# A change to a kernel

A Trainium2 kernel in raw Bass. Each change is traced through the code before it is run; then its result is given, and at the end why.

## The inputs

From the reference program:

~~~python
D_MODEL = 2048
BATCH = 1
SEQ = 512
DEPTH = 1
PLE_DIM = 256
ATT_HEADS = 16
ATT_HD = 64
ATT_W = ATT_HEADS * ATT_HD
ROT_DIM = ATT_HD // 4
ROPE_THETA = 500000.0
DILATION_CFG = ((128, 1), (512, 4), (2048, 16))
HG_HEADS = 8
HG_DK = 128
HG_DV = 128
HG_W = HG_HEADS * HG_DV
HG_F = HG_HEADS * HG_DK
HG_CHUNK = 64
MIX_W = ATT_W + HG_W
SPLITS = (ATT_W, ATT_W, ATT_W, ATT_W,
          HG_F, HG_F, HG_F, HG_W, HG_W)
IN_W = sum(SPLITS)
SPLIT_IDX = [int(i) for i in np.cumsum(SPLITS)[:-1]]
EPS = 1e-6
NEG = -1e30
DEPTH_2 = 2
HEAD_DIM = 128
RET_HEADS = 6
RET_W = RET_HEADS * HEAD_DIM
RET_CHUNK = 128
DIFF_HEADS = 4
DIFF_QK = HEAD_DIM // 2
DIFF_W = DIFF_HEADS * HEAD_DIM
Q_BLOCK = 128
LRU_W = 768
LRU_BLOCKS = 8
LRU_BW = LRU_W // LRU_BLOCKS
CONV_W = 4
LRU_C = 8.0
D_MIX = RET_W + DIFF_W + LRU_W
SPLIT_SIZES = (RET_W, RET_W, RET_W, RET_W,
               DIFF_W, DIFF_W, DIFF_W, DIFF_W,
               LRU_W, LRU_W)
D_IN = sum(SPLIT_SIZES)
def setup_inputs(seed=0):
    out = dict(first_inputs(seed))
    for name, value in second_inputs(seed + 1).items():
        if name != "x":
            out[name + "_2"] = value
    return out
def setup_inputs(seed=0):
    import zlib
    import numpy as np
    out = dict(_drawn_inputs(seed))
    spreads = {}
    factors = {'lb_fwd': 8.0,
     'lb_bwd': 8.0,
     'diff_lambda_k1_2': 2.853,
     'diff_subln_g_2': 3.597,
     'lru_ba_2': 64.0,
     'lru_bx_2': 63.673,
     'lru_conv_b_2': 3.939}
    for name, (base, spread) in spreads.items():
        noise = np.random.default_rng([zlib.crc32(name.encode()), seed]).standard_normal(out[name].shape)
        drawn = base * np.exp(spread * noise) if base else spread * noise
        out[name] = __import__('jax').numpy.asarray(drawn.astype(out[name].dtype))
    for name, factor in factors.items():
        out[name] = (out[name] * factor).astype(out[name].dtype)
    return out
~~~

## The kernel

This version passes the check below. Parts that the changes do not touch are left out, as marked.

~~~python
import math
from contextlib import ExitStack
import numpy as np
import concourse.bass as bass
from concourse import mybir
F32 = mybir.dt.float32
F32R = mybir.dt.float32r
U8 = mybir.dt.uint8
I32 = mybir.dt.int32
ACT = mybir.ActivationFunctionType
ALU = mybir.AluOpType
AX = mybir.AxisListType
P = 128
S = 512
D = 2048
KT = D // P
EPS = 1e-6
NEG = -1e30
ROWS = 36
E_ROW = 16
X_ROW = 14
PRIMED = 1
# ... lines 23 to 27 left out
ATT_W, ATT_HD = 1024, 64
HG_HEADS = 8
PAIRS = 8
LAYERS = 2
RET_HEADS, DIF_HEADS, LRU_TILES = 6, 4, 6
CHUNK_DECAY = [math.exp(128 * math.log1p(-2.0 ** (-5.0 - h))) for h in range(RET_HEADS)]
LRU_BW = 96
T_PP, T_HGG, T_HG, T_ATT, T_OUT, T_PG, T_L2 = 0, 2, 10, 42, 74, 90, 106
R_LX, R_RET, R_DIF, R_LG, R_OUT, PER_LAYER = 0, 6, 30, 46, 52, 68
NT = T_L2 + LAYERS * PER_LAYER
G_PRE, G_POST, G_PLE, G_HG, LBF, LBB = 0, 16, 32, 48, 49, 65
PAR1 = 81
G2_PRE, G2_POST, G2_SUB, CONV_W, CONV_B, BA, BX, LAM = 0, 16, 32, 33, 57, 63, 69, 75
PAR2 = 81
C_INV, C_EPS, C_LAM = 0, 3, 4
CST = 8
# ... lines 44 to 58 left out
class Tile:
    def __init__(self, c, *terms):
        self.c, self.terms = c, terms
    def plus(self, n):
        return Tile(self.c + n, *self.terms)
    def times(self, k, add=0):
        v = self.c * k + add
        for m, i in self.terms:
            v = i * (m * k) + v
        return v
    def pair(self):
        v = self.c // 2
        for m, i in self.terms:
            v = i * (m // 2) + v
        return v
    @property
    def odd(self):
        return self.c % 2
def build(nc, wt, xT, pT, pos1, pos2, par1, par2, dlam, gw, cst, idn, masks, bias, dec, cmask, out):
    ctx = ExitStack()
    with ctx:
        sems = {}
        def sb(name, shape, dt=F32):
            return ctx.enter_context(nc.sbuf_tensor(name, shape, dt))
        def sem(name):
            if name not in sems:
                sems[name] = ctx.enter_context(nc.semaphore(name))
            return sems[name]
# ... lines 87 to 89 left out
        WH = sb("w_high", [P, KT, P], F32R)
        WL = sb("w_low", [P, KT, P], F32R)
        UH = sb("u_high", [P, KT, S], F32R)
        UL = sb("u_low", [P, KT, S], F32R)
        MIX = sb("mixed", [P, KT, S])
        W = sb("work", [P, ROWS, S])
        work_at = nc.sbuf_base - ROWS * S * 4
        XW = nc.alloc_sbuf_tensor_at("next_weights", [P, 16, S], F32R, offset=work_at + E_ROW * S * 4)
        XV = nc.alloc_sbuf_tensor_at("out_weights", [P, 8, S], F32R, offset=work_at + X_ROW * S * 4)
        MSK = sb("level_masks", [P, 8, P], U8)
        ONES = sb("ones", [P, P])
        IDN = sb("identity", [P, P])
        PR1 = sb("params_1", [P, PAR1])
        PR2 = sb("params_2", [P, LAYERS, PAR2])
        LB = sb("lower_bounds", [P, 4, 8])
        DL = sb("lambda_vectors", [P, LAYERS * 4, 64])
        CS = sb("constants", [P, CST])
        SM = sb("small", [P, 64])
# ... lines 108 to 110 left out
        Z = [ctx.enter_context(nc.psum_tensor(f"z{i}", [P, S], F32)) for i in range(2)]
        SC = [ctx.enter_context(nc.psum_tensor(f"scores{i}", [P, S], F32)) for i in range(2)]
        TP = [ctx.enter_context(nc.psum_tensor(f"turned{i}", [P, S], F32)) for i in range(2)]
        OB = ctx.enter_context(nc.psum_tensor("o_bank", [P, S], F32))
        VB = ctx.enter_context(nc.psum_tensor("v_bank", [P, S], F32))
        def row(r, n=1):
            return W[:, r, :] if n == 1 else W[:, r:r + n, :]
# ... lines 118 to 120 left out
        H = 0
        E = E_ROW
        SQ0, SQ1, ACC, RSTD = 32, 33, 34, 35
# ... lines 124 to 142 left out
        GW, XJ, XC = 9, 12, 16
        SPARE = {2: SC[0], 3: SC[1]}
        PG_BANK = {2: SC[0], 3: SC[1]}
        LX_BANK = {2: SC[0], 3: SC[1], 4: TP[0], 5: TP[1]}
        XHI, XLO = (0, 8), (4, 12)
        def four(r, buf=None):
# ... lines 149 to 154 stand in the diff
        ATT_BANKS = [TP[0], TP[1], OB, VB]
        block = ctx.enter_context(nc.Block())
        @block.sync
        def _(sp):
            def load(t):
                sp.dma_start(RAW[:, t.odd, :], wt[t.times(1)]).then_inc(sem("w_raw1" if t.odd else "w_raw0"), 16)
# ... lines 161 to 168 left out
            with sp.Fori(1, NT // 2) as g:
                for o in range(2):
                    t = Tile(o, (2, g))
                    sp.wait_ge(sem("l_ready"), t.times(4, -4))
# ... lines 173 to 188 left out
                        WH[:, 4 * q:4 * q + 4, :].bitcast(F32), ALU.subtract).then_inc(sem("l_ready"), 1)
# ... lines 190 to 194 left out
                        four(XHI[x] + q, buf).bitcast(F32), ALU.subtract).then_inc(sem("l_ready"), 1)
            def add_residual(tiles):
                pool.wait_ge(sem("x0_loaded"), 16)
                pool.wait_ge(sem("h_loaded"), LAYERS * 64 + 64)
# ... lines 199 to 202 left out
                        pool.tensor_tensor(W[:, m, :], W[:, m, :], MIX[:, m, :], ALU.add).then_inc(sem("h_new"), 1)
# ... lines 204 to 226 left out
        def _(pe):
            def quarter(t, q, gen=None, spare=None, behind=2):
                bank = Z[t.odd] if spare is None else spare
                if q == 0 and spare is None:
                    if t.c in (T_HGG, T_HGG + 1) and not t.terms:
                        pe.wait_ge(sem("e_out"), 16)
                    else:
                        pe.wait_ge(sem("z_free"), t.times(1, 1 - T_HGG - behind))
                pe.wait_ge(sem("l_ready"), t.times(4, q + 1))
                for k in range(4 * q, 4 * q + 4):
                    if gen is not None:
                        pe.wait_ge(sem("u_ready"), gen * 16 + k + 1)
                    for n, (w, u) in enumerate(((WH, UH), (WH, UL), (WL, UH))):
# ... lines 240 to 259 stand in the diff
                    pe.wait_ge(sem("z_free"), t.times(1, -T_HGG if block == 1 else -T_HGG - 1))
                if k % 4 == 0:
                    pe.wait_ge(sem("l_ready"), t.times(4, 4 + q + 1))
                pe.wait_ge(sem("u_ready"), gen * 16 + k + 1)
                c = slice((k - 4 * q) * P, (k - 4 * q + 1) * P)
                hi = [XV[:, XHI[0] + q, c], WH[:, k, :]]
                lo = [XV[:, XLO[0] + q, c], WL[:, k, :]]
# ... lines 267 to 270 left out
                if k % 4 == 3:
                    mm.then_inc(sem("w_free"), 2)
# ... lines 273 to 279 left out
            def sum_rows(src, bank, wait, done):
                pe.wait_ge(*wait)
                pe.matmul(bank[:], ONES[:], src, start=True, stop=True).then_inc(sem(done), 1)
            def sum_rows_last(n):
                pe.wait_ge(sem("sq_used"), PRIMED + n + 15)
                pe.matmul(OB[:], ONES[:], row(ACC), start=True, stop=False)
                pe.wait_ge(sem("sq_ready"), n + 16)
                pe.matmul(OB[:], ONES[:], row(SQ1), start=False, stop=True).then_inc(sem("sq_used"), 1)
# ... lines 288 to 316 left out
                    turn_v(row(VT), (sem("z_free"), j * 4 + (T_HG + 4 - T_HGG)), "hv_turned")
# ... lines 318 to 395 left out
                    turn_v(row(VTA), (sem("z_free"), T_L2 + l * PER_LAYER + R_RET + 4 * h + 3 - T_HGG), "rv_turned")
# ... lines 397 to 487 left out
            for m in range(KT):
                t, n = divmod(m, 8)
                if n % 2 == 0:
                    pe.wait_ge(sem("l_ready"), 4 * t + n // 2 + 1)
# ... lines 492 to 497 left out
                mm.then_inc(sem("w_free") if n % 2 else sem("e_even"), 1)
            for m in range(8):
                for q in range(4):
                    quarter(Tile(T_HGG + m), q, 0 if m == 0 else None, SPARE.get(m), 4 if m in (4, 5) else 2)
                if m == 2:
                    pe.wait_ge(sem("consts"), 16)
                    pe.wait_ge(sem("ones_set"), 1)
                    sum_rows(row(ACC), OB, (sem("sq_used"), PRIMED + 16), "ss_done")
            step(Tile(T_HG))
            with pe.Fori(1, HG_HEADS) as i:
                step(Tile(T_HG, (4, i)), work="hg", j=i - 1)
            step(Tile(T_ATT), work="hg", j=HG_HEADS - 1)
            step(Tile(T_ATT + 4), work="att", j=0, between={7: lambda: pe.wait_ge(sem("hg_done"), PRIMED + HG_HEADS)})
            with pe.Fori(2, PAIRS) as i:
                step(Tile(T_ATT, (4, i)), work="att", j=i - 1, late=i - 2)
# ... lines 513 to 534 stand in the diff
                        if m == 4 and q == 1:
                            sum_rows(row(ACC), OB, (sem("sq_used"), PRIMED + l * 32 + 64), "ss_done")
                step(Tile(T_L2 + R_RET, (PER_LAYER, l)), behind=(6, 6, 2, 2))
                for h in range(1, RET_HEADS + 1):
                    if h == 1:
                        pe.wait_ge(sem("gw_loaded"), l * 16 + 16)
# ... lines 541 to 552 left out
                last = l * DIF_HEADS + DIF_HEADS - 1
                for m in range(4, LRU_TILES):
                    for q in range(4):
                        quarter(Tile(T_L2 + R_LG + m, (PER_LAYER, l)), q)
                        if (m, q) == (4, 0):
                            dif_values(last, 2)
                            dif_turn(last, 3)
                        if (m, q) == (5, 0):
                            dif_values(last, 3)
                        if (m, q) == (5, 2):
# ... lines 563 to 573 stand in the diff
                n = t.plus(1)
                act.wait_ge(sem("w_raw1" if n.odd else "w_raw0"), n.pair() * 16 + 16)
                act.wait_ge(sem("w_free"), t.times(4, q + 1) if taken is None else taken)
                act.activation(WH[:, 4 * q:4 * q + 4, :],
                               RAW[:, n.odd, 512 * q:512 * q + 512].rearrange("p (k c) -> p k c", k=4),
                               ACT.Copy).then_inc(sem("h_ready"), 1)
            def high_apart(t, q, x, buf=None):
                act.wait_ge(sem("w_raw1" if t.odd else "w_raw0"), t.pair() * 16 + 16)
                act.activation(four(XHI[x] + q, buf),
                               RAW[:, t.odd, 512 * q:512 * q + 512].rearrange("p (k c) -> p k c", k=4),
                               ACT.Copy).then_inc(sem("h_ready"), 1)
            def copy(dst, src, done=None, **kw):
                i = act.activation(dst, src, ACT.Copy, **kw)
                if done:
                    i.then_inc(sem(done), 1)
            def inv_root(bank, dst, width, wait, done, out=None):
                act.wait_ge(*wait)
                act.activation(dst, bank[:], ACT.Ln, bias=CS[:, C_EPS:C_EPS + 1], scale=1.0 / width)
                act.drain()
                act.activation(dst if out is None else out, dst, ACT.Exp, scale=-0.5).then_inc(sem(done), 1)
# ... lines 594 to 655 left out
            def ret_work(j, p, load=None, b=None, cl=None):
                if p == 9:
                    if cl is not None:
                        act.wait_ge(sem("cl_ready"), cl)
                    for g in range(2):
                        act.wait_ge(sem("gate_done"), j * 2 + g + 1)
                        act.wait_ge(sem("scan_done"), PRIMED + j)
                        act.activation(row(LR + g), SC[g][:], ACT.Exp, bias=SM[:, 32 + 6 * g + b:33 + 6 * g + b],
                                       scale=-1.0).then_inc(sem("gate_read"), 1)
# ... lines 665 to 697 left out
            def dif_work(j, p, late=None):
                at = GROUPED
                if p in at["softmax"]:
                    a = at["softmax"][p]
                    w = (a + 1) * P
                    for hd in range(2):
# ... lines 704 to 706 left out
                        act.activation(row(PRB + hd)[:, 0:w], row(SMR + hd)[:, 0:w], ACT.Exp, bias=SM[:, hd:hd + 1],
                                       scale=-1.0, accum_out=SM[:, 2 + hd:3 + hd]).then_inc(sem("dexp_done"), 1)
# ... lines 709 to 719 left out
            def step(t, gate=None, gates=None, hg=None, work=None, j=None, apart=False, between={}, **kw):
                for p in range(16):
# ... lines 722 to 731 left out
                    if hg is not None and p in (3, 7, 11):
                        act.wait_ge(sem("sg_bounded"), hg * 3 + p // 4 + 1)
                        sigmoid(SE, "sg_exp")
                    if hg is not None and p == 15:
                        hg_copies(hg, 1)
                    if gate is not None and p == 15:
# ... lines 738 to 773 stand in the diff
                            high(tt, q)
                    act.wait_ge(sem("w_free"), tt.times(4, 4) if taken is None else taken)
                    act.wait_ge(sem("sq_used"), PRIMED + used)
                    bank = Z[s] if bank is None else bank
                    act.activation(row(SQ0 + s), bank[:], ACT.Square).then_inc(sem("sq_ready"), 1)
                    copy(MIX[:, m, :], bank[:], "z_free", scale=gain[:, bass.ds(m, 1)])
                for s in range(2):
                    one(t.plus(s), s, s, n, s == 0 or pair, taken=t.times(4, 8) if pair else None, bank=FIRST[1 if n == 16 else 2][s])
                    if loads:
                        loads[s]()
                for s in range(2):
                    one(t.plus(2 + s), 2 + s, s, n + s + 1, bank=None if s else OUT_BANK)
                with act.Fori(2, KT // 2 - 1) as i:
                    for s in range(2):
                        one(Tile(t.c + s, *t.terms, (2, i)), i * 2 + s, s, i * 2 + n + s - 1)
                one(t.plus(14), 14, 0, n + 13)
                if last == "three":
# ... lines 791 to 800 stand in the diff
                                  ).then_inc(sem(done), 16)
            act.dma_start(MIX[:, 14:16, :], pT.rearrange("k p t -> p k t")).then_inc(sem("p_loaded"), 16)
            act.dma_start(PR1[:], par1).then_inc(sem("cs_loaded"), 16)
            act.dma_start(CS[:], cst).then_inc(sem("cs_loaded"), 16)
            act.preload_act_table_set("natural_log_exp_and_others")
# ... lines 806 to 808 left out
            for q in range(4):
                act.wait_ge(sem(f"w_first{q}" if q < 3 else "w_raw0"), 16)
                act.activation(WH[:, 4 * q:4 * q + 4, :], RAW[:, 0, 512 * q:512 * q + 512].rearrange("p (k c) -> p k c", k=4),
                               ACT.Copy).then_inc(sem("h_ready"), 1)
# ... lines 813 to 818 left out
            for m in range(KT):
                if m % 2 == 0:
                    act.wait_ge(sem("e_even"), m // 2 + 1)
                else:
                    act.wait_ge(sem("w_free"), m // 2 + 1)
# ... lines 824 to 892 left out
            def next_output(q):
                high(Tile(T_OUT + 1), q, 4 * T_OUT + 2 * q + 2)
            step(Tile(T_OUT - 4), gate=PAIRS + 7, work="att", j=PAIRS - 2, late=PAIRS - 3, apart=True,
                 between={p: lambda q=q: operand_quarter(q) for p, q in ((13, 0), (14, 1), (15, 2))})
            step(None, work="att", j=PAIRS - 1, late=PAIRS - 2, at=LAST_PAIR, between={0: lambda: operand_quarter(3), 6: late_tile,
                 **{p: lambda q=q: next_output(q) for p, q in ((5, 0), (9, 1), (13, 2))}})
            act.wait_ge(sem("att_done"), PRIMED + PAIRS)
            copy(UH[:, 15, :], MIX[:, 15, :], "uh_ready")
            def layer_params(l):
                for n in range(2):
                    act.wait_ge(sem("lam_dot"), l + 1)
                    act.activation(SM[:, 10 + n:11 + n], SM[:, 8 + n:9 + n], ACT.Exp).then_inc(sem("lam_exp"), 1)
# ... lines 905 to 915 stand in the diff
                act.wait_ge(sem("w_free"), t.times(4, 4))
                act.activation(row(SQ0 + s), (Z[s] if bank is None else bank)[:], ACT.Exp, scale=-1.0).then_inc(sem("z_free"), 1)
            def pg_square(m, s, cnt):
                act.wait_ge(sem("pg_prod"), cnt)
                act.activation(row(SQ0 + s), MIX[:, m, :], ACT.Square).then_inc(sem("sq_ready"), 1)
                act.drain()
                copy(MIX[:, m, :], MIX[:, m, :], scale=PR1[:, G_PLE:G_PLE + 16][:, bass.ds(m, 1)])
# ... lines 923 to 933 left out
            with act.Fori(2, KT // 2 - 1) as i:
                for s in range(2):
                    m = i * 2 + s
                    pg_slot(Tile(T_PG + s, (2, i)), m, s, ((i * 2 + (s - 1), 1 - s, i * 2 + s),))
            pg_slot(Tile(T_PG + 14), 14, 0, ((13, 1, 14),))
            for q in range(4):
                high_apart(Tile(T_L2), q, 0)
# ... lines 941 to 955 stand in the diff
                                  ).then_inc(sem("h_stored"), 16)
                for m in range(KT):
                    act.wait_ge(sem("sq_used"), PRIMED + l * 32 + 48 + max(m - 1, 0))
                    act.activation(row(SQ0 + m % 2), row(H + m), ACT.Square).then_inc(sem("sq_ready"), 1)
                    if m == 3:
                        high(Tile(T_L2 + 2, (PER_LAYER, l)), 3, three + 12)
                    if m in (5, 8, 11, 14):
                        high(Tile(T_L2 + R_LX + 3, (PER_LAYER, l)), m // 3 - 1)
                act.wait_ge(sem("w_free"), three + 12)
# ... lines 965 to 967 left out
                for m in range(4, LRU_TILES):
                    for q in range(4):
                        high(Tile(T_L2 + R_LX + m, (PER_LAYER, l)), q)
                        if m == 4 and q == 2:
                            inv_root(OB, row(RSTD), D, (sem("ss_done"), l + 2), "rstd_ready")
# ... lines 973 to 976 left out
                act.dma_start(W[:, GW:GW + 3, :], gw[l].rearrange("p (r t) -> p r t", r=3)).then_inc(sem("gw_loaded"), 16)
# ... lines 978 to 982 left out
                step(Tile(T_L2 + R_RET, (PER_LAYER, l)), gate=l * 16 + 16,
                     between={p: lambda n=n: join(n) for p, n in ((1, 0), (3, 1), (10, 2), (13, 3))})
# ... lines 985 to 995 left out
                last = l * DIF_HEADS + DIF_HEADS - 1
# ... lines 997 to 1004 left out
                for q in range(4):
# ... lines 1006 to 1012 left out
                    if q == 2:
                        act.wait_ge(sem("dif_done"), PRIMED + last + 1)
# ... lines 1015 to 1018 left out
                def next_output(q):
                    high(t.plus(1), q, t.times(4, 2 * q + 2))
                for q in range(3):
                    next_output(q)
                def behind_second():
                    next_output(3)
                    load_h(out, "h_loaded")
                    if l + 1 < LAYERS:
# ... lines 1027 to 1033 stand in the diff
                act.dma_start(out[a:b].rearrange("m p t -> p m t"), W[:, H + a:H + b, :]).then_inc(sem("h_stored"), 16)
            act.wait_ge(sem("h_stored"), LAYERS * 64 + 96)
            act.wait_ge(sem("last_stored"), 64)
        @block.vector
        def _(v):
            def wait_apart(name, value):
                value = value if isinstance(value, int) else v.to_reg(value)
                v.wait_ge(sem("ones_set"), 1)
                v.wait_ge(sem(name), value)
            def rstd_mul(t, dst, bank=None, taken=None):
                v.drain()
                v.wait_ge(sem("w_free"), t.times(4, 4) if taken is None else taken)
                v.tensor_tensor(dst, (Z[t.odd] if bank is None else bank)[:], row(RSTD), ALU.mult).then_inc(sem("z_free"), 1)
# ... lines 1047 to 1063 left out
                v.wait_ge(sem("w_free"), t.times(4, 4))
# ... lines 1065 to 1070 left out
                i.then_inc(sem("z_free"), 1)
# ... lines 1072 to 1124 left out
            def merge(bank, levels):
                for slot, n in enumerate(levels):
                    src = bank[:, slot * P:(slot + 1) * P]
# ... lines 1128 to 1347 left out
            def low_tile(m, n, src, scale):
                v.wait_ge(sem("uh_ready"), m + 1 + n)
                hi = UH[:, m, :].bitcast(F32)
                if scale is None:
                    v.tensor_tensor(UL[:, m, :], src[:, m, :], hi, ALU.subtract).then_inc(sem("u_ready"), 1)
                else:
                    v.scalar_tensor_tensor(out=UL[:, m, :], in0=src[:, m, :], scalar=scale[:, bass.ds(m, 1)], in1=hi,
                                           op0=ALU.mult, op1=ALU.subtract).then_inc(sem("u_ready"), 1)
# ... lines 1356 to 1358 left out
            def sum_squares(n, last=True):
                def one(s, cnt, first=False):
                    v.wait_ge(sem("sq_ready"), cnt)
                    if first:
                        i = v.tensor_copy(row(ACC), row(SQ0))
                    else:
                        i = v.tensor_tensor(row(ACC), row(ACC), row(SQ0 + s), ALU.add)
                    i.then_inc(sem("sq_used"), 1)
                    v.drain()
# ... lines 1368 to 1375 left out
            def scale_tile(m):
                v.tensor_tensor(MIX[:, m, :], MIX[:, m, :], ROOT[:], ALU.mult).then_inc(sem("tile_scaled"), 1)
            def scale_tiles(m, k):
                r = ROOT[:]
                r = bass.AP(r.tensor, r.offset, [r.ap[0], [0, k], [1, S]])
                v.tensor_tensor(MIX[:, m:m + k, :], MIX[:, m:m + k, :], r, ALU.mult)
            def add_tiles(m, k):
# ... lines 1383 to 1401 stand in the diff
                    v.tensor_tensor(DL[:, 4 * l + 2 * n, :], DL[:, 4 * l + 2 * n, :], DL[:, 4 * l + 2 * n + 1, :], ALU.mult)
                v.drain()
                for n in range(2):
                    i = v.tensor_reduce(SM[:, 8 + n:9 + n], DL[:, 4 * l + 2 * n, :], AX.X, ALU.add)
                i.then_inc(sem("lam_dot"), 1)
                lam = PR2[:, l, LAM:LAM + 6]
# ... lines 1408 to 1506 left out
            for i in (1, 2):
                step(Tile(T_HG + 4 * i), hg=i, work="hg", j=i - 1,
                     between={p: lambda i=i, n=n: angles(i + 1, n) for p, n in ((6, 0), (10, 1), (13, 2))})
# ... lines 1510 to 1526 left out
            step(Tile(T_OUT - 4), rot=tb, scales=sc1, take="qt_ready", gate=(15, 15), open_gate=True, work="att", j=PAIRS - 2,
                 late=PAIRS - 3)
            step(None, work="att", j=PAIRS - 1, late=PAIRS - 2, at=LAST_PAIR, fin=15,
                 between={p: lambda p=p: low_some(p) for p in range(8)})
            v.drain()
# ... lines 1532 to 1538 stand in the diff
                v.drain()
                v.tensor_tensor(MIX[:, m, :], row(SQ0 + s), MIX[:, m, :], ALU.mult).then_inc(sem("pg_prod"), 1)
            def pg_sum(s, cnt, first=False):
                v.wait_ge(sem("sq_ready"), cnt)
                if first:
                    i = v.tensor_copy(row(ACC), row(SQ0))
                else:
                    i = v.tensor_tensor(row(ACC), row(ACC), row(SQ0 + s), ALU.add)
                i.then_inc(sem("sq_used"), 1)
# ... lines 1548 to 1552 left out
            for a, b, loads in ((1, 4, ()), (4, 6, (1,)), (6, 7, (2, 3))):
                for q in loads:
                    v.wait_ge(sem(f"e{q}_loaded"), 16)
                with v.Fori(a, b) as i:
                    for s in range(2):
                        pg_tile(i * 2 + s, s, i * 2 + (T_PG + s - 1))
# ... lines 1559 to 1567 stand in the diff
                    if m == LRU_TILES - 1:
                        for n in range(2):
                            lru_conv(n, l)
                    rstd_mul(Tile(T_L2 + R_LX + m, (PER_LAYER, l)), row(XC + m + 1), LX_BANK.get(m),
                             4 * (T_L2 + l * PER_LAYER) + 12 if m < 3 else None)
                v.wait_ge(sem("tab2_loaded"), l * 48 + 48)
# ... lines 1574 to 1581 left out
                step(Tile(T_L2 + R_RET, (PER_LAYER, l)), rot=(CTR, STR, 64), scales=scr, ret=l * RET_HEADS, gate=(gl, 0),
                     between={p: lambda m=m: lru_conv(m, l) for p, m in ((0, 2), (4, 3), (7, 4), (9, 5))})
# ... lines 1584 to 1614 left out
            v.wait_ge(sem("h_loaded"), LAYERS * 64 + 64)
# ... lines 1616 to 1630 left out
def cols(v):
    return v.reshape(-1, P).T
def constants():
# ... lines 1634 to 1654 left out
    for w, dil in ((128, 1), (512, 4), (2048, 16)):
        half = (w // 2) // dil
        count += (d % dil == 0) & (np.abs(d) // dil <= half)
    bias = np.where(count > 0, np.log(np.maximum(count, 1)), NEG).astype(np.float32)
    bias = np.ascontiguousarray(bias.reshape(4, P, S).transpose(1, 0, 2))
# ... lines 1660 to 1668 left out
def layout(i):
# ... lines 1670 to 1676 left out
    parts = [pp, w1[order1], tiles(np.concatenate([i["w_out"][0][ATT_W:], i["w_out"][0][:ATT_W]])), tiles(i["w_pg"][0])]
# ... lines 1678 to 1690 left out
        both = []
# ... lines 1692 to 1720 left out
~~~

## The check

Each version is built for the chip and then run in the instruction-level simulator with its race detector on. The run must end, and the outputs must be finite and agree with the reference within bounds. A version can fail by a data race, a semaphore race, a deadlock, NaN or inf, wrong values, a read of memory that it has not written, or a refusal by the build. The simulator fills memory that was never written with NaN and refuses most reads of bytes that still belong to an earlier tile. The race detector takes semaphore waits and drains, with what follows from them, as order. Queue order serves between TensorE's matmuls and transposes, except in the row-tile case below; on another engine it does not order a compute instruction's write after an earlier compute instruction's read, whatever the distance. It also counts as data races, when nothing orders them, two engines on one PSUM bank and 32-partition quadrant, reads included; two matmuls from different row tiles of one tiling mode into one bank and quadrant; and two Pool instructions in which different Q7 cores both read or both write the same 16 partitions, the cores being counted from each operand's start partition. A wait on an engine's compute instruction covers its earlier compute instructions. Most reads of SBUF or PSUM bytes last written under another tensor's name are refused, padding included.

## Change 1, to the kernel above

~~~diff
--- before.py
+++ after.py
@@ -149,6 +149,8 @@
             return (XW if buf is None else buf)[:, r, :].rearrange("p (k c) -> p k c", k=4)
         PH, PL = UL[:, 12:14, :], UL[:, 14:16, :]
         ROOT = TP[1]
+        SPLIT_BANK, SUM_BANK = TP[0], VB
+        HALVES = [slice(0, S // 2), slice(S // 2, S)]
         OUT_BANK = SC[0]
         FIRST = {1: [Z[0], Z[1]], 2: [Z[0], VB]}
         LAST = [SC[0], SC[1], TP[0], OB, Z[0], Z[1]]
@@ -240,20 +242,55 @@
                         mm = pe.matmul(bank[:], w[:, k, :], u[:, k, :], start=(k == 0 and n == 0),
                                        stop=(k == KT - 1 and n == 2))
                 mm.then_inc(sem("w_free"), 1)
-            def three_tiles(t, gen):
-                pe.wait_ge(sem("z_free"), t.times(1, -T_HGG))
-                for q in range(4):
-                    pe.wait_ge(sem("l_ready"), t.times(4, 8 + q + 1))
-                    for k in range(4 * q, 4 * q + 4):
-                        pe.wait_ge(sem("u_ready"), gen * 16 + k + 1)
-                        c = slice((k - 4 * q) * P, (k - 4 * q + 1) * P)
-                        hi = [XW[:, r + q, c] for r in XHI] + [WH[:, k, :]]
-                        lo = [XW[:, r + q, c] for r in XLO] + [WL[:, k, :]]
-                        for x, bank in enumerate((Z[0], Z[1], SC[0])):
-                            for n, (w, u) in enumerate(((hi, UH), (hi, UL), (lo, UH))):
-                                mm = pe.matmul(bank[:], w[x], u[:, k, :], start=(k == 0 and n == 0),
-                                               stop=(k == KT - 1 and n == 2))
-                    mm.then_inc(sem("w_free"), 3)
+            def three_tiles(t, gen, g, n, at):
+                pe.wait_ge(sem("z_free"), t.times(1, -T_HGG - 1))
+                for half, cols in enumerate(HALVES):
+                    for q in range(4):
+                        if half == 0:
+                            pe.wait_ge(sem("l_ready"), t.times(4, 8 + q + 1))
+                        for k in range(4 * q, 4 * q + 4):
+                            if half == 0:
+                                pe.wait_ge(sem("u_half"), g * 16 + k + 1)
+                            else:
+                                pe.wait_ge(sem("u_ready"), gen * 16 + k + 1)
+                            c = slice((k - 4 * q) * P, (k - 4 * q + 1) * P)
+                            hi = [XW[:, r + q, c] for r in XHI] + [WH[:, k, :]]
+                            lo = [XW[:, r + q, c] for r in XLO] + [WL[:, k, :]]
+                            for x, bank in enumerate((Z[0], Z[1], SC[0])):
+                                for i, (w, u) in enumerate(((hi, UH), (hi, UL), (lo, UH))):
+                                    mm = pe.matmul(bank[:, cols], w[x], u[:, k, cols], start=(k == 0 and i == 0),
+                                                   stop=(k == KT - 1 and i == 2))
+                            if half == 0 and k == at:
+                                sum_second_half(n)
+                        if half == 1:
+                            mm.then_inc(sem("w_free"), 3)
+            def split_tile(t, n, g, at):
+                pe.wait_ge(sem("z_free"), t.times(1, -1 - T_HGG))
+                for half, cols in enumerate(HALVES):
+                    for q in range(4):
+                        if half == 0:
+                            pe.wait_ge(sem("l_ready"), t.times(4, q + 1))
+                        for k in range(4 * q, 4 * q + 4):
+                            for i, (w, u) in enumerate(((WH, UH), (WH, UL), (WL, UH))):
+                                mm = pe.matmul(SPLIT_BANK[:, cols], w[:, k, :], u[:, k, cols], start=(k == 0 and i == 0),
+                                               stop=(k == KT - 1 and i == 2))
+                        if half == 1:
+                            mm.then_inc(sem("w_free"), 1)
+                            if q == at:
+                                sum_first_half(n, g)
+                    if half == 0:
+                        mm.then_inc(sem("z_half"), 1)
+            def sum_first_half(n, g):
+                c = HALVES[0]
+                pe.wait_ge(sem("sq_used"), PRIMED + n + 15)
+                pe.matmul(SUM_BANK[:, c], ONES[:], row(ACC)[:, c], start=True, stop=False)
+                pe.wait_ge(sem("sq_half"), g + 1)
+                pe.matmul(SUM_BANK[:, c], ONES[:], row(SQ1)[:, c], start=False, stop=True).then_inc(sem("sum_half"), 1)
+            def sum_second_half(n):
+                c = HALVES[1]
+                pe.matmul(OB[:, c], ONES[:], row(ACC)[:, c], start=True, stop=False)
+                pe.wait_ge(sem("sq_ready"), n + 16)
+                pe.matmul(OB[:, c], ONES[:], row(SQ1)[:, c], start=False, stop=True).then_inc(sem("sq_used"), 1)
             def pair_step(t, k, gen, block=1):
                 q = k // 4
                 if k == 0:
@@ -513,22 +550,26 @@
             step(None, work="att", j=PAIRS - 1, late=PAIRS - 2, at=LAST_PAIR, between={p: lambda p=p: pair_step(Tile(T_OUT), p - 1, 1) for p in range(1, 16)})
             pair_step(Tile(T_OUT), 15, 1)
             third_tiles(Tile(T_OUT))
-            with pe.Fori(2, KT // 2) as i:
+            with pe.Fori(2, KT // 2 - 1) as i:
                 for s in range(2):
                     for q in range(4):
                         quarter(Tile(T_OUT + s, (2, i)), q)
-            sum_rows_last(16)
-            three_tiles(Tile(T_PG), 2)
+            for q in range(4):
+                quarter(Tile(T_OUT + 14), q)
+            split_tile(Tile(T_OUT + 15), 16, 0, 0)
+            three_tiles(Tile(T_PG), 2, 0, 16, 1)
             for m in range(3, 6):
                 for q in range(4):
                     quarter(Tile(T_PG + m), q, None, PG_BANK.get(m), 4)
-            with pe.Fori(3, KT // 2) as i:
+            with pe.Fori(3, KT // 2 - 1) as i:
                 for s in range(2):
                     for q in range(4):
                         quarter(Tile(T_PG + s, (2, i)), q)
-            sum_rows_last(32)
+            for q in range(4):
+                quarter(Tile(T_PG + 14), q)
+            split_tile(Tile(T_PG + 15), 32, 1, 2)
             for l in range(LAYERS):
-                three_tiles(Tile(T_L2 + l * PER_LAYER), l * 2 + 3)
+                three_tiles(Tile(T_L2 + l * PER_LAYER), l * 2 + 3, l + 1, 64 if l else 32, 1 if l else 4)
                 for m in range(3, LRU_TILES):
                     for q in range(4):
                         quarter(Tile(T_L2 + R_LX + m, (PER_LAYER, l)), q, None, LX_BANK[m])
@@ -563,11 +604,18 @@
                             dif_turn_back(last)
                 two_tiles(Tile(T_L2 + R_OUT + l * PER_LAYER), l * 2 + 4)
                 third_tiles(Tile(T_L2 + R_OUT + l * PER_LAYER))
-                with pe.Fori(2, KT // 2) as i:
+                with pe.Fori(2, KT // 2 - 1) as i:
                     for s in range(2):
                         for q in range(4):
                             quarter(Tile(T_L2 + R_OUT + l * PER_LAYER + s, (2, i)), q)
-                sum_rows_last(l * 32 + 64)
+                for q in range(4):
+                    quarter(Tile(T_L2 + R_OUT + l * PER_LAYER + 14), q)
+                if l + 1 < LAYERS:
+                    split_tile(Tile(T_L2 + R_OUT + l * PER_LAYER + 15), l * 32 + 64, l + 2, 0)
+                else:
+                    for q in range(4):
+                        quarter(Tile(T_L2 + R_OUT + l * PER_LAYER + 15), q)
+                    sum_rows_last(l * 32 + 64)
         @block.scalar
         def _(act):
             def high(t, q, taken=None):
@@ -738,36 +786,40 @@
                         gate_sigmoid(gate)
                     if gates is not None and q == 3:
                         gate_sigmoid(gates + s)
-            def operand(t, src, scale=None, new=None, late=None, weights=True, done=None, taken=None, third=None):
-                act.wait_ge(sem("w_free"), t.times(4))
-                for q, (a, b) in enumerate(((0, 8), (8, 12), (12, 14), (14, 16))):
-                    if late is not None and a == 14:
-                        act.wait_ge(*late)
-                    parts = ((0, 2), (2, 5), (5, 8)) if third is not None and q == 0 else ((a, b),)
-                    for n, (x, y) in enumerate(parts):
-                        with act.Fori(x, y) as m:
-                            if new is not None:
-                                act.wait_ge(sem("h_new"), m + 1 + new)
-                            if scale is None:
-                                act.activation(UH[:, m, :], src[:, m, :], ACT.Copy).then_inc(sem("uh_ready"), 1)
-                            else:
-                                act.activation(UH[:, m, :], src[:, m, :], ACT.Copy,
-                                               scale=scale[:, bass.ds(m, 1)]).then_inc(sem("uh_ready"), 1)
-                        if third is not None and q == 0:
-                            high(t.plus(1), n + 1, third - 2 + n)
-                    if weights:
-                        high(t, q)
-                    if done is not None:
-                        done(q, a, b)
-                    if taken is not None and q < 3:
-                        high(t.plus(2), q, taken + 3 * q)
+            def root_half(half, wait, done):
+                c = HALVES[half]
+                act.wait_ge(*wait)
+                act.activation(row(ACC)[:, c], (OB if half else SUM_BANK)[:, c], ACT.Ln, bias=CS[:, C_EPS:C_EPS + 1], scale=1.0 / D)
+                act.drain()
+                act.activation(ROOT[:, c], row(ACC)[:, c], ACT.Exp, scale=-0.5).then_inc(sem(done), 1)
+            def operand(t, g, new, second, scale=None, done=None):
+                n = t.times(4)
+                steps = {0: lambda: high(t.plus(1), 1, n - 2), 3: lambda: high(t.plus(1), 2, n - 1), 5: lambda: high(t.plus(1), 3, n)}
+                for half, cols in enumerate(HALVES):
+                    for m in range(KT):
+                        if half:
+                            act.wait_ge(sem("h_new"), m + 1 + new)
+                        else:
+                            act.wait_ge(sem("h_half"), g * 16 + m + 1)
+                        act.activation(UH[:, m, cols], W[:, H + m, cols], ACT.Copy,
+                                       scale=1.0 if scale is None else scale[:, m:m + 1]).then_inc(sem("uh_ready" if half else "uh_half"), 1)
+                        if half == 0 and m in steps:
+                            steps[m]()
+                        if half == 0 and m in second:
+                            second[m]()
+                        if half and m in (7, 11, 13, 15):
+                            q = (7, 11, 13, 15).index(m)
+                            if done is not None:
+                                done(q, *((0, 8), (8, 12), (12, 14), (14, 16))[q])
+                            if q < 3:
+                                high(t.plus(2), q, n + 3 + 3 * q)
             def squares(t, n):
                 for m in range(KT):
                     act.wait_ge(sem("sq_used"), PRIMED + n + max(m - 1, 0))
                     act.activation(row(SQ0 + m % 2), row(H + m), ACT.Square).then_inc(sem("sq_ready"), 1)
                     if m % 4 == 3:
                         high(t, m // 4)
-            def out_slots(t, n, gain, root, loads=(), last="next", pair=False):
+            def out_slots(t, n, gain, root, loads=(), last="next", pair=False, split=None):
                 def one(tt, m, s, used, first=False, quarters=4, taken=None, bank=None):
                     for q in range(quarters):
                         if not first:
@@ -791,10 +843,22 @@
                     for x in range(2):
                         for q in range(4):
                             high_apart(t.plus(16 + x), q, x)
-                one(t.plus(15), 15, 1, n + 14, quarters=0)
                 if last == "three":
+                    a = HALVES[0]
+                    act.wait_ge(sem("z_half"), split + 1)
+                    act.wait_ge(sem("sq_used"), PRIMED + n + 14)
+                    act.activation(row(SQ1)[:, a], SPLIT_BANK[:, a], ACT.Square).then_inc(sem("sq_half"), 1)
+                    copy(MIX[:, 15, a], SPLIT_BANK[:, a], scale=gain[:, 15:16])
                     high(t.plus(17), 0, t.times(4, 61))
-                inv_root(OB, row(ACC), D, (sem("sq_used"), PRIMED + n + 16), root, ROOT[:])
+                    root_half(0, (sem("sum_half"), split + 1), "root_half")
+                else:
+                    one(t.plus(15), 15, 1, n + 14, quarters=0)
+                    inv_root(OB, row(ACC), D, (sem("sq_used"), PRIMED + n + 16), root, ROOT[:])
+            def out_second(t, n, gain):
+                b = HALVES[1]
+                act.wait_ge(sem("w_free"), t.times(4, 64))
+                act.activation(row(SQ1)[:, b], SPLIT_BANK[:, b], ACT.Square).then_inc(sem("sq_ready"), 1)
+                copy(MIX[:, 15, b], SPLIT_BANK[:, b], "z_free", scale=gain[:, 15:16])
             def load_h(src, done):
                 for g in range(4):
                     act.dma_start(W[:, H + 4 * g:H + 4 * g + 4, :], src[4 * g:4 * g + 4].rearrange("m p t -> p m t")
@@ -905,11 +969,11 @@
                 act.wait_ge(sem("lam_abs"), l + 1)
                 act.activation(SM[:, 18:24], SM[:, 12:18], ACT.Exp, scale=-1.0).then_inc(sem("lam_e"), 1)
             out_slots(Tile(T_OUT), 16, PR1[:, G_POST:G_POST + 16], "root_ready",
-                      (lambda: None, lambda: (next_output(3), load_h(xT, "h_loaded"), layer_params(0))), last="three", pair=True)
+                      (lambda: None, lambda: (next_output(3), load_h(xT, "h_loaded"), layer_params(0))), last="three", pair=True, split=0)
             def load_e(q, a, b):
                 act.dma_start(MIX[:, a:b, :], e_dram[a:b].rearrange("m p t -> p m t")).then_inc(sem(f"e{q}_loaded"), 16)
-            operand(Tile(T_PG), W[:, H:H + 16, :], new=0, weights=False, done=load_e, taken=4 * T_PG + 3,
-                    third=4 * T_PG)
+            operand(Tile(T_PG), 0, 0, {2: lambda: out_second(Tile(T_OUT), 16, PR1[:, G_POST:G_POST + 16]),
+                                       4: lambda: root_half(1, (sem("sq_used"), PRIMED + 32), "root_ready")}, done=load_e)
             high(Tile(T_PG + 2), 3, 4 * T_PG + 12)
             def pg_evict(t, s, cnt, bank=None):
                 act.wait_ge(sem("sq_used"), PRIMED + cnt)
@@ -941,15 +1005,31 @@
             pg_square(14, 0, 15)
             for q in range(4):
                 high_apart(Tile(T_L2 + 1), q, 1)
-            pg_evict(Tile(T_PG + 15), 1, 32 + 14)
-            for q in range(4):
-                high(Tile(T_L2 + 1), q, 4 * T_L2 - 3 + q)
-            pg_square(15, 1, 16)
-            inv_root(OB, row(ACC), D, (sem("sq_used"), PRIMED + 48), "root_ready", ROOT[:])
+            def pg_evict_half(half, wait, done):
+                c = HALVES[half]
+                act.wait_ge(*wait)
+                act.activation(row(SQ1)[:, c], SPLIT_BANK[:, c], ACT.Exp, scale=-1.0).then_inc(sem(done), 1)
+            def pg_square_half(half, wait, done):
+                c = HALVES[half]
+                act.wait_ge(*wait)
+                act.activation(row(SQ1)[:, c], MIX[:, 15, c], ACT.Square).then_inc(sem(done), 1)
+                act.drain()
+                copy(MIX[:, 15, c], MIX[:, 15, c], scale=PR1[:, G_PLE + 15:G_PLE + 16])
+            act.wait_ge(sem("sq_used"), PRIMED + 32 + 14)
+            pg_evict_half(0, (sem("z_half"), 2), "ze_half")
+            high(Tile(T_L2 + 1), 0, 4 * T_L2 - 3)
+            pg_square_half(0, (sem("pg_half"), 1), "sq_half")
+            root_half(0, (sem("sum_half"), 2), "root_half")
             for l in range(LAYERS):
                 three = 4 * (T_L2 + l * PER_LAYER)
-                operand(Tile(T_L2, (PER_LAYER, l)), W[:, H:H + 16, :], PR2[:, l, G2_PRE:G2_PRE + 16], l * 16 + 16,
-                        weights=False, taken=three + 3, third=three if l else None)
+                if l:
+                    second = {2: lambda: out_second(Tile(T_L2 + R_OUT), 64, PR2[:, 0, G2_POST:G2_POST + 16]),
+                              4: lambda: root_half(1, (sem("sq_used"), PRIMED + 80), "root_ready")}
+                else:
+                    second = {1: lambda: pg_evict_half(1, (sem("w_free"), 4 * T_L2), "z_free"),
+                              4: lambda: pg_square_half(1, (sem("pg_prod"), 16), "sq_ready"),
+                              6: lambda: root_half(1, (sem("sq_used"), PRIMED + 48), "root_ready")}
+                operand(Tile(T_L2 + l * PER_LAYER), l + 1, l * 16 + 16, second, PR2[:, l, G2_PRE:G2_PRE + 16])
                 act.wait_ge(sem("h_new"), l * 16 + 32)
                 for g in range(4):
                     act.dma_start(out[4 * g:4 * g + 4].rearrange("m p t -> p m t"), W[:, H + 4 * g:H + 4 * g + 4, :]
@@ -1027,7 +1107,7 @@
                         layer_params(l + 1)
                 out_slots(Tile(T_L2 + R_OUT, (PER_LAYER, l)), l * 32 + 64, PR2[:, l, G2_POST:G2_POST + 16], "root_ready",
                           loads=(lambda: act.wait_ge(sem("h_stored"), l * 64 + 64), behind_second),
-                          last="three" if l + 1 < LAYERS else "none", pair=True)
+                          last="three" if l + 1 < LAYERS else "none", pair=True, split=l + 2)
             n = LAYERS * 16 + 16
             for a, b in ((0, 2), (2, 4), (4, 6), (6, 8), (8, 9), (9, 10)):
                 act.wait_ge(sem("h_new"), n + b)
@@ -1383,19 +1463,41 @@
                 v.drain()
                 v.tensor_tensor(W[:, H + m:H + m + k, :], W[:, H + m:H + m + k, :], MIX[:, m:m + k, :],
                                 ALU.add).then_inc(sem("h_new"), k)
-            def new_operand(root, n, loaded, scale=None):
-                wait_apart("root_ready", root)
+            def new_operand(root, n, g, loaded, scale=None, between={}):
+                wait_apart("root_half", g + 1)
                 v.wait_ge(sem("x0_loaded"), 16)
                 v.wait_ge(sem("h_loaded"), loaded)
-                lows = 0
-                for m, k in ((0, 1), (1, 1), (2, 1), (3, 1), (4, 2), (6, 2), (8, 2), (10, 2), (12, 2), (14, 2)):
-                    scale_tiles(m, k)
-                    add_tiles(m, k)
-                    while lows < m:
-                        low_tile(lows, n, W[:, H:H + 16, :], scale)
-                        lows += 1
-                for m in range(lows, 16):
-                    low_tile(m, n, W[:, H:H + 16, :], scale)
+                for half, cols in enumerate(HALVES):
+                    if half:
+                        wait_apart("root_ready", root)
+                    lows = 0
+                    for m, k in ((0, 1), (1, 1), (2, 2), (4, 2), (6, 2), (8, 2), (10, 2), (12, 2), (14, 2)):
+                        b = ROOT[:, cols]
+                        b = bass.AP(b.tensor, b.offset, [b.ap[0], [0, k], [1, S // 2]])
+                        v.tensor_tensor(MIX[:, m:m + k, cols], MIX[:, m:m + k, cols], b, ALU.mult)
+                        v.drain()
+                        x = W[:, H + m:H + m + k, cols]
+                        v.tensor_tensor(x, x, MIX[:, m:m + k, cols], ALU.add).then_inc(sem("h_new" if half else "h_half"), k)
+                        while lows < m:
+                            low_half(lows, n, g, half, scale)
+                            lows += 1
+                        if half == 0 and m in between:
+                            between[m]()
+                    for m in range(lows, KT):
+                        low_half(m, n, g, half, scale)
+            def low_half(m, n, g, half, scale):
+                c = HALVES[half]
+                if half:
+                    v.wait_ge(sem("uh_ready"), m + 1 + n)
+                else:
+                    v.wait_ge(sem("uh_half"), g * 16 + m + 1)
+                hi = UH[:, m, c].bitcast(F32)
+                done = "u_ready" if half else "u_half"
+                if scale is None:
+                    v.tensor_tensor(UL[:, m, c], W[:, H + m, c], hi, ALU.subtract).then_inc(sem(done), 1)
+                else:
+                    v.scalar_tensor_tensor(out=UL[:, m, c], in0=W[:, H + m, c], scalar=scale[:, m:m + 1], in1=hi,
+                                           op0=ALU.mult, op1=ALU.subtract).then_inc(sem(done), 1)
             def layer_params(l):
                 v.wait_ge(sem("par_loaded"), 32 * LAYERS)
                 for n in range(2):
@@ -1532,7 +1634,7 @@
             low_tile(15, 16, MIX[:], None)
             layer_params(0)
             sum_squares(16, last=False)
-            new_operand(1, 32, 64)
+            new_operand(1, 32, 0, 64)
             def pg_tile(m, s, cnt):
                 v.wait_ge(sem("z_free"), cnt)
                 sigmoid_of(SQ0 + s)
@@ -1559,9 +1661,19 @@
                         pg_sum(s, i * 2 + 32 + s + 1)
             pg_tile(14, 0, T_PG + 13)
             pg_sum(0, 47)
-            pg_tile(15, 1, T_PG + 14)
+            def pg_last_half(half, wait, done):
+                c = HALVES[half]
+                v.wait_ge(*wait)
+                s = row(SQ1)[:, c]
+                v.tensor_scalar(s, s, 1.0, None, ALU.add)
+                v.drain()
+                v.reciprocal(s, s)
+                v.drain()
+                v.tensor_tensor(MIX[:, 15, c], s, MIX[:, 15, c], ALU.mult).then_inc(sem(done), 1)
+            pg_last_half(0, (sem("ze_half"), 1), "pg_half")
             for l in range(LAYERS):
-                new_operand(l + 2, l * 32 + 48, l * 64 + 64, PR2[:, l, G2_PRE:G2_PRE + 16])
+                new_operand(l + 2, l * 32 + 48, l + 1, l * 64 + 64, PR2[:, l, G2_PRE:G2_PRE + 16],
+                            {} if l else {2: lambda: pg_last_half(1, (sem("z_free"), T_PG + 16 - T_HGG), "pg_prod")})
                 sum_squares(l * 32 + 48)
                 wait_apart("rstd_ready", l + 2)
                 for m in range(LRU_TILES):
~~~

### Trace

1. Hunks in order.
- Names: `SPLIT_BANK` = TP[0], `SUM_BANK` = VB, `HALVES` = columns 0:256 and 256:512. ROOT stays TP[1].
- PE: `three_tiles` runs by halves on Z[0], Z[1], SC[0]. `split_tile` runs tile 15 into TP[0]. The sums go to VB and OB. Semaphores: u_half, z_half, sq_half, sum_half.
- PE main: loops shortened, tile 14 apart, tile 15 split. The last layer keeps the old tail.
- ACT: `root_half`, a halved `operand`, a split `out_slots`, `out_second`.
- ACT after T_OUT and T_PG: new calls, `pg_evict_half`, `pg_square_half`; semaphores ze_half, pg_half, root_half, uh_half.
- DVE: `new_operand` by halves, `low_half`, `pg_last_half`; semaphore h_half.

2. Counts for the first split tile, T_OUT+15 = 89. Its wait is `t.times(1, -1 - T_HGG)` = 86. Tile 2 brings z_free to 1, so tile t brings it to t-1, and 86 means tile 87 is done. `three_tiles(Tile(T_PG), ...)` waits for 90-3 = 87, which is tile 88. Z[0] and Z[1] were last used by 88 and 87, and tile 89 is in TP[0], so the lowered value suits the two Z banks.

3. Can the new handshake deadlock? Tile 89 moves w_free through 357, 358, 359, 360. After q=0 of half 1, `sum_first_half(16, 0)` waits for sq_used PRIMED+31 and sq_half 1. ACT gives sq_half after z_half 1, which PE has already given. PE then sends sum_half 1, ACT's `root_half(0, ...)` runs, and DVE passes `wait_apart("root_half", 1)`. DVE gives h_half 1, 2, 4, and so on. ACT at m=0 needs h_half 1, then `high(t.plus(1), 1, n - 2)` needs w_free 358, which PE reaches. At m=2 `out_second` needs w_free `times(4, 64)` = 4·74+64 = 360, also reached.

4. PE in `three_tiles`: for k=1 it needs u_half 2, which DVE gives after adding tiles 2 and 3, with uh_half 2 from ACT. At k == 1 it enters `sum_second_half(16)`, waiting for sq_ready 32 from `out_second`. ACT reaches that at m=2 after h_half 3. PE then raises sq_used to PRIMED+32, and ACT's `root_half(1, ...)` at m=4 passes. No cycle appears in this chain.

5. The second split tile, T_PG+15 = 105, has z_half 2. ACT waits for it, raises ze_half 1, and DVE runs `pg_last_half(0, ...)` and raises pg_half 1. ACT squares and raises sq_half 2. PE after q=2 needs `sq_half` g+1 = 2. It closes. The ACT `high(Tile(T_L2 + 1), 0, 4 * T_L2 - 3)` needs 421, the first increment of half 1, before PE reaches the sum.

6. Do the two halves spoil accumulation? `start=(k == 0 and i == 0)` in half 1 clears the has_written bits of the whole bank, not its data (the Trainium skill's PSUM page). Half 0 has ended by then and receives no further accumulating matmul. The same holds for Z[0], Z[1] and SC[0], each in its own bank, and for VB and OB, whose pairs of matmuls are single groups. Values stand.

7. Who touches TP[0] while half 1 is computed? TP[i] is `[P, S]` F32, 512·4 = 2048 bytes, exactly one bank, so both column halves lie in one bank and in the same four quadrants. After the last matmul of half 0, PE does `mm.then_inc(sem("z_half"), 1)` and goes straight to half 1: `pe.matmul(SPLIT_BANK[:, cols], ...)` with cols 256:512. In half 1 the l_ready wait is skipped, and no other wait stands before q=0's 12 matmuls.

8. ACT does `act.wait_ge(sem("z_half"), split + 1)`, then sq_used PRIMED+30, then `act.activation(row(SQ1)[:, a], SPLIT_BANK[:, a], ACT.Square)` and `copy(MIX[:, 15, a], SPLIT_BANK[:, a], ...)`. These read columns 0:256 of TP[0]. The z_half wait orders them after half 0's matmuls only. Could something hold PE until the reads end? The first PE wait that ACT feeds is sq_half in `sum_first_half`, placed after q=0 of half 1. The 12 matmuls for k=0..3 come before it, unordered against the Square. The copy carries no semaphore on this path, so the later quarters, q=1..3, are not ordered against it either.

9. The addresses are disjoint, but the Trainium skill's PSUM page states that a TensorE write with a ScalarE read on one bank and quadrant collides even at disjoint columns, and asks for a guard by bank × quadrant. The check's race detector counts the same pair. For tile 105, `pg_evict_half(0, (sem("z_half"), 2), ...)` reads TP[0] in the same way, with sq_half awaited only after q=2.

10. ROOT = TP[1] has the same shape of sharing. DVE half 0 multiplies with `ROOT[:, 0:256]` for m = 6, 8, ... 14. ACT's `root_half(1, ...)` at m=4 has waited only for h_half 5, supplied by the add of tiles 4 and 5, and for sq_used from PE. Its Exp writes `ROOT[:, 256:512]` while DVE may be reading the bank for tiles 6 onward. Nothing orders those, so it is a second ScalarE and VectorE conflict, met later.

11. Sum banks: ACT's Ln reads VB after sum_half, and PE's next sum uses OB. The Ln of half 1 waits for sq_used, given by the OB matmul. These two are ordered.

12. Legality: the widest new PSUM access is 256 fp32 columns, inside one bank. The DVE multiply has one PSUM input, ROOT, with MIX in SBUF. `scale[:, m:m + 1]` is a [P,1] slice, and no SBUF tensor is added. No build refusal shows in the printed lines.

13. Weighing: no deadlock shows in the printed handshakes, and the arithmetic looks sound. The earliest fault is the PE write of half 1 into TP[0] beside the ACT Square and copy of half 0, at tile 89. It is structural, since the split tile exists to overlap exactly these two. The ROOT conflict follows. The forecast is a data race by PSUM bank conflict.

Verdict before the run: it fails with a data race (chance of passing: 3 in 100).

### Result

The version failed with a data race.

~~~text
PsumBankConflict: PSUM bank conflict (core 0): Activation READ(turned0) and the earlier PE WRITE(turned0) both use PSUM bank 4, partitions 0-31, and nothing orders them: the earlier instruction is PE instruction #6621 and engine Activation is only synchronized with PE instructions through #6609.
Prior Instruction I-3596 :  PE Matmult out=[dt.float32@turned0_set+256:[[512, 128], [1, 256]]] in=[dt.float32r@u_high_set+1792:[[8192, 128], [1, 256]], dt.float32r@w_low_set+384:[[2048, 128], [1, 128]]] start_tensor_calc=False stop_tensor_calc=False tile_size=(128, 128) tile_position=(0, 0)  update:S[w_free]++1
Current Instruction I-13458 : ACT Activation wait:S[sq_used]>=31 out=[dt.float32@work_set+16896:[[18432, 128], [1, 256]]] in=[dt.float32@turned0_set:[[512, 128], [1, 256]], 0, 1, 0] func=ActivationFunctionType.Square  update:S[sq_half]++1
~~~

## Trying a fix

Steps 7 to 9 found this: ACT's Square of turned0 columns 0:256, waiting for `sq_used` 31, meets PE #6621 at +256; ACT knows PE only through #6609. The halves need separate banks: half 1 moves to SC[1]. Step 10's ROOT overlap is cured by placing root half 1 in TP[0].

~~~diff
--- before.py
+++ after.py
@@ -151,4 +151,5 @@
         ROOT = TP[1]
         SPLIT_BANK, SUM_BANK = TP[0], VB
+        SPLIT_SECOND, ROOT_SECOND = SC[1], TP[0]
         HALVES = [slice(0, S // 2), slice(S // 2, S)]
         OUT_BANK = SC[0]
@@ -273,5 +274,5 @@
                         for k in range(4 * q, 4 * q + 4):
                             for i, (w, u) in enumerate(((WH, UH), (WH, UL), (WL, UH))):
-                                mm = pe.matmul(SPLIT_BANK[:, cols], w[:, k, :], u[:, k, cols], start=(k == 0 and i == 0),
+                                mm = pe.matmul((SPLIT_SECOND if half else SPLIT_BANK)[:, cols], w[:, k, :], u[:, k, cols], start=(k == 0 and i == 0),
                                                stop=(k == KT - 1 and i == 2))
                         if half == 1:
@@ -792,5 +793,5 @@
                 act.activation(row(ACC)[:, c], (OB if half else SUM_BANK)[:, c], ACT.Ln, bias=CS[:, C_EPS:C_EPS + 1], scale=1.0 / D)
                 act.drain()
-                act.activation(ROOT[:, c], row(ACC)[:, c], ACT.Exp, scale=-0.5).then_inc(sem(done), 1)
+                act.activation((ROOT_SECOND if half else ROOT)[:, c], row(ACC)[:, c], ACT.Exp, scale=-0.5).then_inc(sem(done), 1)
             def operand(t, g, new, second, scale=None, done=None):
                 n = t.times(4)
@@ -858,6 +859,6 @@
                 b = HALVES[1]
                 act.wait_ge(sem("w_free"), t.times(4, 64))
-                act.activation(row(SQ1)[:, b], SPLIT_BANK[:, b], ACT.Square).then_inc(sem("sq_ready"), 1)
-                copy(MIX[:, 15, b], SPLIT_BANK[:, b], "z_free", scale=gain[:, 15:16])
+                act.activation(row(SQ1)[:, b], SPLIT_SECOND[:, b], ACT.Square).then_inc(sem("sq_ready"), 1)
+                copy(MIX[:, 15, b], SPLIT_SECOND[:, b], "z_free", scale=gain[:, 15:16])
             def load_h(src, done):
                 for g in range(4):
@@ -1009,5 +1010,5 @@
                 c = HALVES[half]
                 act.wait_ge(*wait)
-                act.activation(row(SQ1)[:, c], SPLIT_BANK[:, c], ACT.Exp, scale=-1.0).then_inc(sem(done), 1)
+                act.activation(row(SQ1)[:, c], (SPLIT_SECOND if half else SPLIT_BANK)[:, c], ACT.Exp, scale=-1.0).then_inc(sem(done), 1)
             def pg_square_half(half, wait, done):
                 c = HALVES[half]
@@ -1473,5 +1474,5 @@
                     lows = 0
                     for m, k in ((0, 1), (1, 1), (2, 2), (4, 2), (6, 2), (8, 2), (10, 2), (12, 2), (14, 2)):
-                        b = ROOT[:, cols]
+                        b = (ROOT_SECOND if half else ROOT)[:, cols]
                         b = bass.AP(b.tensor, b.offset, [b.ap[0], [0, k], [1, S // 2]])
                         v.tensor_tensor(MIX[:, m:m + k, cols], MIX[:, m:m + k, cols], b, ALU.mult)
~~~

PE's second half and ACT's first-half reads now use different banks, and so do the two root halves. Later users of SC[1] and TP[0] come after the second-half `u_ready` counts, which follow the ACT evictions and DVE multiplies. Semaphore counts stay unchanged. The remaining risk is an earlier user of SC[1] in a left-out line, or a semaphore or data race elsewhere in this large change that the first message hid. Chance of passing: 66 in 100.

The patched version passed the check.

The run confirms that no check fault is left with the split halves in TP[0] and SC[1] and the root halves in TP[1] and TP[0]; the patched version was not run on a chip. The patch cures the fault: it adds no wait and gives up no overlap of the change. The root hunks were not tested apart from the split-bank hunks, so the root group is not proven to be needed. The printed code shows no further place to mend.

## Why change 1 failed

The deciding rule is stated by the check and by the Trainium skill's PSUM page: two engines on one bank and quadrant conflict when nothing orders them, even at disjoint columns. Before the change, `one` read tile 15 from its Z bank only after `w_free` counted the whole tile.

A chip would be harmed when the accesses overlap: the page measured error 1004 and mostly wrong data for the reader. This kernel on a chip is not run.

The trace in hindsight. The forecast was right. Steps 7 and 8 decided it: the bank and the Square are those that the message names, and its matmul #6621 is the last of the 12.

Two slips, both in step 10. The first: "has waited only for h_half 5" and sq_used. ACT has also waited for w_free 358 and 359 in `steps` and 360 in `out_second`. These come from PE and do not order DVE's later reads of ROOT.

The second: "Nothing orders those" is false from tile 8 on. After the add of tiles 6 and 7, `low_half` for tile 5 waits for the sixth `uh_half` of this operand. ACT gives it at m=5, after the Exp of `root_half(1, ...)` at m=4, so the multiplies from m=8 on are ordered after that Exp. Only the multiply at m=6 is unordered against it, and for that one the suspicion stands.

That second conflict was not reported. The patched version does not have it, since `ROOT_SECOND` puts half 1 in TP[0]. The tile-105 pair of step 9 was not reported either, and `SPLIT_SECOND` removes it. The failing version stopped at the race, so its result does not settle steps 3 to 5 on deadlock; the patched version, with the same waits and counts, ran to its end.

To carry over. When a matmul tile is split by columns so that another engine can read the first half early, check whether both halves lie in one PSUM bank and quadrant. If they do, a semaphore for the first half alone does not order the read against the second half's writes.
